# A change to a kernel

A Trainium2 kernel in raw Bass for eight cores. Each change is traced through the code before it is run; then its result is given, and at the end why.

## The inputs

From the reference program:

~~~python
D_MODEL = 1024
BATCH = 16
SEQ = 2048
DEPTH = 2
DEC_BATCH = 128
DEC_SEQ = 8
PAST_LEN = 16384
PAGE_SIZE = 128
N_HEADS = 8
N_KV_HEADS = 2
HEAD_DIM = 64
GQA_GROUP = N_HEADS // N_KV_HEADS
ATTN_WIDTH = N_HEADS * HEAD_DIM
KV_WIDTH = N_KV_HEADS * HEAD_DIM
POOL_WINDOWS = (2, 4, 8, 16)
POOL_WIDTH = D_MODEL - ATTN_WIDTH
POOL_GROUP = POOL_WIDTH // len(POOL_WINDOWS)
POOL_HIST = max(POOL_WINDOWS) - 1
MIX_WIDTH = ATTN_WIDTH + POOL_WIDTH
IN_WIDTH = ATTN_WIDTH + 2 * KV_WIDTH + POOL_WIDTH
WINDOW = 128
BLOCK = WINDOW
ROT_DIM = HEAD_DIM // 4
ROPE_THETA = 500000.0
D_FF = 4 * D_MODEL
N_META = 16
RMS_EPS = 1e-5
kernel_name = "hymba_pool_swa_sink_hybrid_step"
def setup_inputs(seed: int = 0) -> dict:
    key = jax.random.key(seed)
    ks = jax.random.split(key, 17)
    n = lambda k, s, sc=1.0: jax.random.normal(k, s, jnp.float32) * sc
    return {
        "x_prompt": n(ks[0], (BATCH, SEQ, D_MODEL)),
        "x_sample": n(ks[1], (DEC_BATCH, DEC_SEQ, D_MODEL)),
        "cache_k": n(ks[2], (DEPTH, DEC_BATCH, WINDOW, N_KV_HEADS, HEAD_DIM)),
        "cache_v": n(ks[3], (DEPTH, DEC_BATCH, WINDOW, N_KV_HEADS, HEAD_DIM)),
        "state_pool": n(ks[4], (DEPTH, DEC_BATCH, POOL_HIST, POOL_WIDTH)),
        "meta_tokens": n(ks[5], (N_META, D_MODEL)),
        "ln1": 1.0 + n(ks[6], (DEPTH, D_MODEL), 0.02),
        "w_in": n(ks[7], (DEPTH, D_MODEL, IN_WIDTH), D_MODEL ** -0.5),
        "attn_sinks": n(ks[8], (DEPTH, N_HEADS), 0.5),
        "pool_w": n(ks[9], (DEPTH, len(POOL_WINDOWS), POOL_GROUP, POOL_GROUP), POOL_GROUP ** -0.5),
        "pool_scale": 1.0 + n(ks[10], (DEPTH, POOL_WIDTH), 0.1),
        "w_out": n(ks[11], (DEPTH, MIX_WIDTH, D_MODEL), MIX_WIDTH ** -0.5),
        "ln2": 1.0 + n(ks[12], (DEPTH, D_MODEL), 0.02),
        "w_up": n(ks[13], (DEPTH, D_MODEL, D_FF), D_MODEL ** -0.5),
        "w_down": n(ks[14], (DEPTH, D_FF, D_MODEL), D_FF ** -0.5),
        "ln_f": 1.0 + n(ks[15], (D_MODEL,), 0.02),
    }
~~~

## The kernel

This version passes the check below. Parts that the changes do not touch are left out, as marked.

~~~python
import contextlib
import numpy as np
import ml_dtypes
import concourse.bass as bass
import concourse.mybir as mybir
from concourse.bass_utils import run_bass_kernel_spmd
F32 = mybir.dt.float32
BF16 = mybir.dt.bfloat16
AF = mybir.ActivationFunctionType
ALU = mybir.AluOpType
AX = mybir.AxisListType
D = 1024
L = 2
# ... lines 14 to 17 left out
SCALE = 0.125
EPS = 1e-5
# ... lines 20 to 27 left out
class Buf:
    def __init__(self, name):
        self.name = name
        self.writers = []
        self.gen_base = []
        self.readers = []
        self.sem = None
        self.cnt = 0
        self.excl = False
# ... lines 37 to 39 left out
class Sched:
# ... lines 41 to 44 left out
    def op(self, eng, fn, reads=(), writes=(), pwrites=(), dma=0, sembuf=None, cost=None, nbytes=0, after=()):
        o = Op()
        o.eng, o.fn, o.dma, o.ndma, o.sembuf = eng, fn, bool(dma), dma, sembuf
# ... lines 48 to 51 left out
        o.cost = (cost if cost is not None else DEFAULT_COST[eng], nbytes)
# ... lines 53 to 74 left out
        for b in writes:
            b.writers = [o.idx]
            b.gen_base = [o.idx]
            b.readers = []
        for b in pwrites:
            b.writers.append(o.idx)
        return o.idx
# ... lines 82 to 88 stand in the diff
    n = len(ops)
    succ = [[] for _ in range(n)]
    indeg = [0] * n
    for o in ops:
        indeg[o.idx] = len(o.deps)
        for d in o.deps:
            succ[d].append(o.idx)
    ready_t = [0.0] * n
    pend = {e: set() for e in ENGS}
    for o in ops:
# ... lines 99 to 105 stand in the diff
        best = None
        for e in ENGS:
            if not pend[e]:
                continue
            tfree = eng_free[e]
            cand = min((max(tfree, ready_t[i]), ops[i].cls, i) for i in pend[e])
            k2 = (cand[0], cand[2])
            if best is None or k2 < best[0]:
                best = (k2, e)
        (st, idx), e = best
        pend[e].discard(idx)
        o = ops[idx]
# ... lines 118 to 125 stand in the diff
            eng_free[e] = fin
        o.start, o.end = st, fin
        order[e].append(idx)
        done += 1
        for s_ in succ[idx]:
# ... lines 131 to 137 left out
def lower(nc, sched, stack, final_bufs):
# ... lines 139 to 150 left out
    for e in ENGS:
        for idx in order[e]:
# ... lines 153 to 159 left out
            elif o.has_dep:
                key = (o.eng, o.epoch)
                if key not in esem:
                    esem[key] = newsem("e_%s_%d" % key)
# ... lines 164 to 203 left out
    return np.asarray(a, dtype=np.float32).astype(ml_dtypes.bfloat16)
def make_consts():
# ... lines 206 to 220 left out
    for T in range(4):
# ... lines 222 to 231 left out
    for g, w in enumerate(WINS):
        own = ((t - tp >= 0) & (t - tp < w)).astype(np.float32) / w - (tp == t)
# ... lines 234 to 242 left out
        s_, i_ = t // 8, t % 8
        so = ((sp_ == s_) & (i_ - ip_ >= 0) & (i_ - ip_ < w)).astype(np.float32) / w - (tp == t)
        B[12 + g] = so
        for hh in range(2):
# ... lines 247 to 255 left out
    for ti in range(18):
# ... lines 257 to 270 left out
class Banks:
    def __init__(self, free):
        self.free = list(free)
    def take(self, n):
        if len(self.free) < n:
            return None
        got, self.free = self.free[:n], self.free[n:]
        return got
# ... lines 279 to 286 left out
    def give(self, *banks):
        self.free.extend(banks)
def build_program():
    nc = bass.Bass("TRN2", target_bir_lowering=False)
    dt_in = lambda n, s, d=F32: nc.dram_tensor(n, list(s), d, kind="ExternalInput").ap()
# ... lines 292 to 296 left out
    ck = dt_in("ck", [L, 16, 128, 128])
    cv = dt_in("cv", [L, 16, 128, 128])
    stp = dt_in("stp", [L, 16, 15, 512])
    w_in = dt_in("w_in", [L, D, 1280])
    w_out = dt_in("w_out", [L, D, D])
# ... lines 302 to 304 left out
    gbc = dt_in("gbc", [L, 2, 128, D])
    pscale = dt_in("pscale", [128, L * 4])
    sinkb = dt_in("sinkb", [128, L * 8])
    sinkc = dt_in("sinkc", [128, L * 2])
    lnf = dt_in("lnf", [128, D])
    ident_d = dt_in("ident", [128, 128], BF16)
    masks_d = dt_in("masks", [128, 7, 256], BF16)
    bmat_d = dt_in("bmat", [128, 28, 128], BF16)
# ... lines 313 to 326 left out
    S = Sched()
    stack = contextlib.ExitStack()
    allbufs = []
    def sb(name, shape, dt=F32):
        t = stack.enter_context(nc.sbuf_tensor("s_" + name, list(shape), dt))
        b = Buf(name)
        allbufs.append(b)
        return t, b
    def sbn(name, n, shape, dt=F32):
        ts, bs = [], []
        for i in range(n):
            t, b = sb("%s%d" % (name, i), shape, dt)
            ts.append(t)
            bs.append(b)
        return ts, bs
    h_t, h_b = sbn("h", NSLOT, [128, D])
    xn2T_t, _ = sbn("xn2T", 2, [128, 8, 512], BF16)
    xn2T_b = [[Buf("xn2T_%d_%d" % (q, j)) for j in range(4)] for q in range(2)]
# ... lines 345 to 351 stand in the diff
    ident_t, ident_b = sb("ident", [128, 128], BF16)
    masks_t, masks_b = sb("masks", [128, 7, 256], BF16)
    bmat_t, bmat_b = sb("bmat", [128, 28, 128], BF16)
    rope_t, rope_b = sb("rope", [128, 18, 32])
    lnf_t, lnf_b = sb("lnf", [128, D])
    g_t, g_b = sbn("gbc", 2, [128, D])
    pscale_t, pscale_b = sb("pscale", [128, L * 4])
    sinkb_t, sinkb_b = sb("sinkb", [128, L * 8])
    sinkc_t, sinkc_b = sb("sinkc", [128, L * 2])
    eps_t, eps_b = sb("eps", [128, 1])
    xhat_t, xhat_b = sbn("xhat", 2, [128, D], BF16)
    xnT_t, xnT_b = sbn("xnT", 2, [128, 8, 128], BF16)
# ... lines 364 to 371 stand in the diff
    mix_t, mix_b = sbn("mixT", 2, [128, 8, 128], BF16)
    d_t, d_b = sb("dbf", [128, 4, 128], BF16)
    st_t, st_b = sbn("stat", 8, [128, 64])
    st_b2 = [Buf("statb%d" % i) for i in range(8)]
    st_b3 = [Buf("statc%d" % i) for i in range(8)]
    st_g = [[[Buf("statg%d_%d_%d" % (i, g, k)) for k in range(3)] for g in range(2)] for i in range(8)]
# ... lines 378 to 385 stand in the diff
    ps_t = [ps_all[:, i, :] for i in range(8)]
    ps_b = [Buf("ps%d" % i) for i in range(8)]
    for b in ps_b:
        b.excl = True
    UPB, DNB = (0, 1), (2, 3)
    banks = Banks((4, 5, 6, 7))
# ... lines 392 to 404 left out
    def dmas(eng, pairs, reads=(), writes=(), sembuf=None, after=()):
        def fn(e):
            return [e.dma_start(out=o, in_=i) for (o, i) in pairs]
        return S.op(eng, fn, reads=reads, writes=writes, dma=len(pairs), sembuf=sembuf, after=after,
                    cost=(0.1 if eng == "sp" else 1.0) * len(pairs), nbytes=sum(max(_nbytes(o), _nbytes(i)) for (o, i) in pairs))
    def dma(eng, out, in_, reads=(), writes=(), sembuf=None, after=()):
        return dmas(eng, [(out, in_)], reads=reads, writes=writes, sembuf=sembuf, after=after)
    def act(fn, reads, writes, pw=(), cost=None):
        return S.op("act", fn, reads=reads, writes=writes, pwrites=pw, cost=cost)
    def dve(fn, reads, writes, pw=(), cost=None):
        return S.op("dve", fn, reads=reads, writes=writes, pwrites=pw, cost=cost)
    def pe(fn, reads, writes, pw=(), cost=None):
        return S.op("pe", fn, reads=reads, writes=writes, pwrites=pw, cost=cost)
# ... lines 418 to 423 left out
    first_pe = []
    preloaded = set()
    def load_x(l, ti, hs):
        early = [first_pe[-2]] if l == 0 and 2 <= len(first_pe) < 8 else []
        if l == 1:
            dma("sp", h_t[hs][:], hs_d[ti], reads=[hs_db[ti]], writes=[h_b[hs]], sembuf=h_b[hs])
        elif ti == 0:
            dve(lambda e: e.memset(h_t[hs][:], 0.0), [], [h_b[hs]])
            dma("sp", h_t[hs][112:128, :], meta, writes=[h_b[hs]], sembuf=h_b[hs])
        elif ti == 33:
            dma("sp", h_t[hs][:], x_s, writes=[h_b[hs]], sembuf=h_b[hs])
        else:
            seq, r = divmod(ti - 1, 16)
            dma("sp", h_t[hs][:], x_p[seq, r * 128:(r + 1) * 128, :], writes=[h_b[hs]], sembuf=h_b[hs], after=early)
    def load_att_weights(l):
        dma("sp", g_t[0][:], gbc[l, 0], writes=[g_b[0]], sembuf=g_b[0])
        if l == 0:
            dma("pool", win_t[:], w_in[l].rearrange("(k p) n -> p k n", p=128), writes=[win_b], sembuf=win_b)
            dma("pool", pw_t[:], pool_w[l].rearrange("g c e -> c g e"), writes=[pw_b], sembuf=pw_b)
            dma("pool", wout_t[:], w_out[l].rearrange("(k p) n -> p k n", p=128), writes=[wout_b], sembuf=wout_b)
        else:
# ... lines 445 to 451 stand in the diff
        return w_dn[l][p * 512:(p + 1) * 512, :].rearrange("(c p) n -> p c n", p=128)
    converts = [(win_d.rearrange("p (k n) -> p k n", k=8), w_in[1].rearrange("(k p) n -> p k n", p=128), win_db),
                (wout_d.rearrange("p (k n) -> p k n", k=8), w_out[1].rearrange("(k p) n -> p k n", p=128), wout_db)]
    for p_ in range(NPIECE):
        converts.append((up_d[1, p_].rearrange("p (k n) -> p k n", k=8), up_src(1, p_), up_db[1][p_]))
        converts.append((dn_d[1, p_].rearrange("p (c n) -> p c n", c=4), dn_src(1, p_), dn_db[1][p_]))
    n_cvt = [0]
    def convert_next():
# ... lines 460 to 467 left out
        dma("pool", out, in_, writes=[db, cvt_b[i % 2]], sembuf=cvt_b[i % 2], after=[last])
    SEQ_M = [(l, m) for l in range(L) for m in range(len(MACROS[l]))]
    def load_up(gp):
# ... lines 471 to 476 left out
        if l == 0 and m < 2:
            dma("pool", wup_t[s][:], up_src(l, p), writes=[wup_b[s]], sembuf=wup_b[s])
            if m == 1:
                dma("sp", up_d[l, p], flat, reads=[wup_b[s]], writes=[up_db[l][p]], sembuf=wst_b[0][s])
        else:
            dma("pool", flat, up_d[l, p], reads=[up_db[l][p]], writes=[wup_b[s]], sembuf=wup_b[s])
    def load_dn(gp):
# ... lines 484 to 489 left out
        if l == 0 and m < 2:
            dma("pool", wdn_t[s][:], dn_src(l, p), writes=[wdn_b[s]], sembuf=wdn_b[s])
            if m == 1:
                dma("sp", dn_d[l, p], flat, reads=[wdn_b[s]], writes=[dn_db[l][p]], sembuf=wst_b[1][s])
# ... lines 494 to 501 left out
        return dict(kind="prompt", seq=seq, r=r, rope=1 + r, mask=(1 if r == 0 else 0))
# ... lines 503 to 506 left out
    def prev_slot(ti):
        info = tile_info(ti)
# ... lines 509 to 512 left out
    def stat_i(par):
        k = "stat%d" % par
        i = 4 * par + cnt[k] % 4
        cnt[k] += 1
        return i
    def norm_T(hs, gi, dstT, dstT_b, par, bank):
        i = stat_i(par)
        sT, sB = st_t[i], st_b[i]
# ... lines 521 to 533 left out
            return r
        t_op = pe(tr, [xhb, ident_b], [ps_b[bank]], cost=0.45)
        if gi == 0:
            first_pe.append(t_op)
        act(lambda e: e.activation(out=dstT[:, 0:4, :], in_=trps[:, 0:512].rearrange("p (k t) -> p k t", k=4), func=AF.Copy),
# ... lines 539 to 552 stand in the diff
        while True:
            bk = banks.take(1)
            if bk:
# ... lines 556 to 561 stand in the diff
            if len(banks.free) >= 3:
                pair = banks.take_adjacent()
                if pair:
                    break
            yield False
# ... lines 567 to 579 left out
        qk, qkb = qk_t[par], qk_b[par]
# ... lines 581 to 584 left out
        ri = info["rope"]
# ... lines 586 to 596 left out
        if is_out:
# ... lines 598 to 603 left out
            if kind == "prompt":
                sq = info["seq"]
                dmas("sp", [(nkp[l, sq], kvf_t[:, 0:128]), (nvp[l, sq], kvf_t[:, 128:256])], reads=[kvf_b], sembuf=kvf_b)
                dma("sp", npp[l, sq], uf_t[113:128, :], reads=[uf_b], sembuf=uf_b)
            else:
# ... lines 609 to 612 left out
                dmas("sp", pairs, reads=[kvf_b], sembuf=kvf_b)
                dmas("sp", [(nps[l, s_, 7:15, :], uf_t[8 * s_:8 * s_ + 8, :]) for s_ in range(16)], reads=[uf_b], sembuf=uf_b)
        banks.give(bq, bk_, bu)
        yield True
        while True:
            bk = banks.take(2)
            if bk:
                break
            yield False
# ... lines 622 to 647 stand in the diff
        mix, mixb = mix_t[par], mix_b[par]
        hist_t, hist_b = P_t[par][:, 4:8, :].rearrange("p h s -> p (h s)").rearrange("p (a f) -> p a f", a=2), P_bg[par][1]
        kcT_t, kcT_b = PT_t[par][0:64, 4:8, :, :].rearrange("p h f t -> p (h f t)").rearrange("p (j k t) -> p j k t", j=4, k=2), PT_bg[par][1]
        if kind == "sample":
            dmas("pool", [(hist_t[0:120, hh, :], stp[l, 8 * hh:8 * hh + 8].rearrange("s r f -> (s r) f")) for hh in range(2)],
                 writes=[hist_b], sembuf=hist_b)
        while True:
            bk = banks.take(2)
# ... lines 656 to 659 left out
        def poolB(e):
            r = None
            for g in range(4):
                uo = vu_own[:, 128 + g * 128:128 + (g + 1) * 128]
                dst = ps_t[bdT][:, g * 128:(g + 1) * 128]
# ... lines 665 to 695 left out
        asb = a_t[par]
        if kind != "sample":
            ps_slot = prev_slot(ti)
            if ps_slot is None:
                kT_prev, kT_prev_b, vu_prev, vu_prev_b = kT_own, kT_own_b, vu_own, vu_own_b
            else:
                kT_prev, kT_prev_b = kT_t[ps_slot], kT_b[ps_slot]
                vu_prev, vu_prev_b = vu_t[ps_slot], vu_b[ps_slot]
            P, PT = P_t[par], PT_t[par]
# ... lines 705 to 727 stand in the diff
                                                     op0=ALU.mult, op1=ALU.max),
                    [Ba, sinkb_b], [Ba], cost=0.17)
                dve(lambda e: e.tensor_scalar(out=sT[:, 16 + c0:16 + c1], in0=sT[:, 8 + c0:8 + c1], scalar1=-1.0, scalar2=None, op0=ALU.mult),
                    [Ba], [Ba], cost=0.17)
            def st_exp(g, ba, bb_):
                Ba, Bb, Bc = sG[g]
# ... lines 734 to 742 stand in the diff
                dve(lambda e: e.tensor_tensor(out=sT[:, 32 + c0:32 + c1], in0=sinkb_t[:, l * 8 + c0:l * 8 + c1], in1=sT[:, 16 + c0:16 + c1], op=ALU.add),
                    [Ba, sinkb_b], [Bc], cost=0.17)
                act(lambda e: e.activation(out=sT[:, 40 + c0:40 + c1], in_=sT[:, 32 + c0:32 + c1], func=AF.Exp), [Bc], [Bc], cost=0.23)
                dve(lambda e: e.tensor_tensor(out=sT[:, 48 + c0:48 + c1], in0=sT[:, 40 + c0:40 + c1], in1=sT[:, 24 + c0:24 + c1], op=ALU.add), [Bc, Bb], [Bc], cost=0.17)
                dve(lambda e: e.reciprocal(out=sT[:, 56 + c0:56 + c1], in_=sT[:, 48 + c0:48 + c1]), [Bc], [Bc], cost=0.18)
            def st_pt(g, bpt):
                ptps = ps_t[bpt].bitcast(BF16)
# ... lines 750 to 757 left out
                dst = PT[:, g * 4:(g + 1) * 4, :, :].rearrange("p h f t -> p (h f t)")
                if g == 0:
                    act(lambda e: e.activation(out=dst, in_=ptps[:, :], func=AF.Copy), [ps_b[bpt]], [PTg[g]], cost=1.05)
                else:
                    dve(lambda e: e.tensor_copy(out=dst, in_=ptps[:, :]), [ps_b[bpt]], [PTg[g]], cost=0.69)
            def st_pv(g, bpv):
                Bc = sG[g][2]
                def pv(e):
                    r = None
# ... lines 767 to 774 stand in the diff
                                              in0=ps_t[bpv][:, 0:256].rearrange("p (h d) -> p h d", h=4),
                                              in1=bcast_last(sT[:, 56 + g * 4:60 + g * 4], 64), op=ALU.mult), [ps_b[bpv], Bc], [ag[g]], cost=0.42)
            def st_at(g, baT):
                aTps = ps_t[baT].bitcast(BF16)
                def atr(e):
# ... lines 780 to 823 left out
            banks.give(b)
            yield True
            b, = yield from grab(1)
            st_at(1, b)
# ... lines 828 to 927 stand in the diff
                break
            yield False
        for hf, bo in enumerate(bk):
            def oproj(e, hf=hf, bo=bo):
# ... lines 932 to 940 left out
        while True:
            bk = banks.take(1)
# ... lines 943 to 951 left out
    def att_phase(q):
# ... lines 953 to 957 left out
        while nxt < len(tiles) or inflight:
            if nxt < len(tiles) and len(inflight) < 2 and (not inflight or inflight[-1][1] >= LAG):
# ... lines 960 to 964 left out
                par = 1 - inflight[0][2] if inflight else 0
# ... lines 966 to 972 left out
    def mlp_phase(q):
        l, m = SEQ_M[q]
        tiles = MACROS[l][m]
        nt = len(tiles)
        n = nt * 128
        x2, x2b = xn2T_t[q % 2], xn2T_b[q % 2]
        def up(p, fc):
# ... lines 980 to 986 stand in the diff
                    r = e.matmul(ps_t[bk][:, 0:n], lhsT=wup_t[s][:, k, fc * 128:(fc + 1) * 128],
                                 rhs=x2[:, k, 0:n], start=(k == 0), stop=(k == 7))
                return r
            pe(mm, [wup_b[s]] + [x2b[j] for j in range(nt)], [ps_b[bk]], cost=8 * (n / 2400.0 + 0.0025))
            act(lambda e: e.activation(out=r_t[ri][:, 0:n], in_=ps_t[bk][:, 0:n], func=AF.Relu), [ps_b[bk]], [r_b[ri]], cost=0.18 + n / 1210.0)
# ... lines 992 to 1008 left out
        for fc in range(4):
# ... lines 1010 to 1024 left out
    def finish(l, ti):
        hs = slot_of[(l, ti)]
        if l < L - 1:
            dma("sp", hs_d[ti], h_t[hs][:], reads=[h_b[hs]], writes=[hs_db[ti]], sembuf=h_b[hs])
            return
        info = tile_info(ti)
        par = ti % 2
        i = stat_i(par)
        sT, sB = st_t[i], st_b[i]
# ... lines 1034 to 1036 left out
        act(lambda e: e.activation(out=sT[:, 2:3], in_=sT[:, 1:2], func=AF.Exp, scale=-0.5), [sB], [sB], cost=0.21)
        if info["kind"] == "prompt":
            dst = y_p[info["seq"], info["r"] * 128:(info["r"] + 1) * 128, :]
        else:
            dst = y_s
# ... lines 1042 to 1059 stand in the diff
    att_phase(0)
    for q, (l, m) in enumerate(SEQ_M):
        S.epoch = q // 2
        S.cls = 0
        if q + 1 < len(SEQ_M):
# ... lines 1065 to 1068 left out
        S.cls = 1
        mlp_phase(q)
        if q == 4:
            dma("sp", lnf_t[:], lnf, writes=[lnf_b], sembuf=lnf_b, after=[first_pe[-1]])
        if m in (2, 3):
# ... lines 1074 to 1077 left out
            if l == 0:
                S.cls = 2
                dmas("sp", [(nks[la, :, 0:120, :], ck[la, :, 8:128, :]), (nvs[la, :, 0:120, :], cv[la, :, 8:128, :]),
                            (nps[la, :, 0:7, :], stp[la, :, 8:15, :])], sembuf=out_b, after=[last])
# ... lines 1082 to 1086 left out
def kernel(x_prompt, x_sample, cache_k, cache_v, state_pool, meta_tokens, ln1, w_in, attn_sinks,
# ... lines 1088 to 1090 left out
    meta_tokens, ln1, w_in, attn_sinks, pool_w, pool_scale, w_out, ln2, w_up, w_down, ln_f = map(
        f, (meta_tokens, ln1, w_in, attn_sinks, pool_w, pool_scale, w_out, ln2, w_up, w_down, ln_f))
    if "nc" not in _CACHE:
        _CACHE["nc"] = build_program()[0]
        _CACHE["consts"] = make_consts()
# ... lines 1096 to 1103 stand in the diff
    lnfb = np.broadcast_to(ln_f.reshape(1, D), (128, D))
    shared = {
        "meta": meta_tokens, "w_in": w_in, "w_out": w_out, "pool_w": pool_w, "w_up": w_up, "w_dn": w_down,
        "gbc": f(gbc), "pscale": f(psc), "sinkb": f(skb), "sinkc": f(skc), "lnf": f(lnfb),
        "ident": consts["ident"], "masks": consts["masks"], "bmat": consts["bmat"], "rope": consts["rope"],
# ... lines 1109 to 1129 left out
~~~

## The check

Each version is built for the chip and then run in the instruction-level simulator with its race detector on. The run must end, and the outputs must be finite and agree with the reference within bounds. A version can fail by a data race, a semaphore race, a deadlock, NaN or inf, wrong values, a read of memory that it has not written, or a refusal by the build. The simulator fills memory that was never written with NaN and refuses most reads of bytes that still belong to an earlier tile.

## Change 1, to the kernel above

~~~diff
--- before.py
+++ after.py
@@ -82,7 +82,7 @@
 def _skip_edge(od, o):
     return od.eng == "pe" and o.eng == "pe" and not od.dma and not o.dma
 ENGS = ("pe", "act", "dve", "pool", "sp")
-DMA_BW = 300e3
+DMA_BW = {"pool": 330e3, "sp": 200e3, "act": 200e3}
 HOP_LAT = 0.35
 SELF_LAT = 0.06
 def list_schedule(ops):
@@ -99,7 +99,7 @@
         if indeg[o.idx] == 0:
             pend[o.eng].add(o.idx)
     eng_free = {e: 0.0 for e in ENGS}
-    dma_free = 0.0
+    dma_free = {e: 0.0 for e in ENGS}
     order = {e: [] for e in ENGS}
     done = 0
     while done < n:
@@ -118,8 +118,8 @@
         c, nb = o.cost
         if o.dma:
             issue_end = st + c
-            dma_free = max(issue_end, dma_free) + nb / DMA_BW
-            fin = dma_free + 2.0
+            dma_free[e] = max(issue_end, dma_free[e]) + nb / DMA_BW[e]
+            fin = dma_free[e] + 2.0
             eng_free[e] = issue_end
         else:
             fin = st + c
@@ -345,7 +345,7 @@
     wup_t, wup_b = sbn("wup", 2, [128, 8, 512], BF16)
     wdn_t, wdn_b = sbn("wdn", 2, [128, 4, D], BF16)
     aT_t, aT_b = sbn("aT", 2, [128, 4, 512], BF16)
-    r_t, r_b = sbn("relu", 2, [128, 512])
+    r_t, r_b = sbn("relu", 1, [128, 512])
     win_t, win_b = sb("win", [128, 8, 1280], BF16)
     wout_t, wout_b = sb("wout", [128, 8, D], BF16)
     pw_t, pw_b = sb("pw", [128, 4, 128], BF16)
@@ -364,8 +364,10 @@
     qk_t, qk_b = sbn("qk", 2, [128, 640], BF16)
     rt_t, rt_b = sbn("ropet", 2, [128, 10, 16])
     vu_t, vu_b = sbn("vu", 5, [128, 640], BF16)
-    kT_t, kT_b = sbn("kT", 5, [64, 2, 128], BF16)
-    qT_t, qT_b = sbn("qT", 2, [64, 8, 128], BF16)
+    kT_t, kT_b = sbn("kT", 4, [128, 2, 128], BF16)
+    kTs_t, kTs_b = sb("kTs", [64, 2, 128], BF16)
+    qT_t, qT_b = sbn("qT", 2, [128, 4, 128], BF16)
+    qTs_t, qTs_b = sb("qTs", [64, 8, 128], BF16)
     P_t, _ = sbn("P", 2, [128, 8, 256], BF16)
     PT_t, _ = sbn("PT", 2, [128, 8, 2, 128], BF16)
     a_t, _ = sbn("a", 2, [128, 512], BF16)
@@ -378,8 +380,8 @@
     P_bg = [[Buf("Pg%d_%d" % (i, g)) for g in range(2)] for i in range(2)]
     PT_bg = [[Buf("PTg%d_%d" % (i, g)) for g in range(2)] for i in range(2)]
     a_bg = [[Buf("ag%d_%d" % (i, g)) for g in range(2)] for i in range(2)]
-    kc_t, kc_b = sb("kc", [128, 4, 128], BF16)
-    vc_t, vc_b = sb("vc", [128, 4, 128], BF16)
+    kc_t, kc_b = sbn("kc", 2, [128, 4, 128], BF16)
+    vc_t, vc_b = sbn("vc", 2, [128, 4, 128], BF16)
     uf_t, uf_b = sb("uf", [128, 512])
     kvf_t, kvf_b = d_t[:].rearrange("p g t -> p (g t)").bitcast(F32), d_b
     ps_all = stack.enter_context(nc.psum_tensor("ps_all", [128, 8, 512], F32))
@@ -445,7 +447,8 @@
             dma("pool", win_t[:].rearrange("p k n -> p (k n)"), win_d, reads=[win_db], writes=[win_b], sembuf=win_b)
             dma("pool", pw_t[:], pool_w[l].rearrange("g c e -> c g e"), writes=[pw_b], sembuf=pw_b)
             dma("pool", wout_t[:].rearrange("p k n -> p (k n)"), wout_d, reads=[wout_db], writes=[wout_b], sembuf=wout_b)
-        dma("sp", g_t[1][:], gbc[l, 1], writes=[g_b[1]], sembuf=g_b[1])
+        if l:
+            dma("sp", g_t[1][:], gbc[l, 1], writes=[g_b[1]], sembuf=g_b[1])
     def up_src(l, p):
         return w_up[l][:, p * 512:(p + 1) * 512].rearrange("(k p) n -> p k n", p=128)
     def dn_src(l, p):
@@ -539,14 +542,155 @@
             [ps_b[bank]], [], pw=[dstT_b], cost=0.6)
         dve(lambda e: e.tensor_copy(out=dstT[:, 4:8, :], in_=trps[:, 512:1024].rearrange("p (k t) -> p k t", k=4)),
             [ps_b[bank]], [], pw=[dstT_b], cost=0.43)
+    def lend(parent, child):
+        child.writers = sorted(set(parent.writers + parent.readers + parent.gen_base))
+        child.gen_base = list(child.writers)
+        child.readers = []
+    def give_back(parent, children):
+        for c in children:
+            parent.readers.extend(c.writers + c.readers + c.gen_base)
+    def sample_attention(l, par, qT, qTb, kT_own, kT_own_b, vu_own, vu_own_b, kcT_t, kcT_b, mix, mixb):
+        P, PT, asb = P_t[par], PT_t[par], a_t[par]
+        chains = [[None] * 2 for _ in range(4)]
+        own = []
+        for T in range(2):
+            for g in range(2):
+                c = dict(P=Buf("sP%d%d" % (T, g)), PT=Buf("sPT%d%d" % (T, g)), a=Buf("sa%d%d" % (T, g)), st=Buf("sst%d%d" % (T, g)),
+                         st2=Buf("sstb%d%d" % (T, g)), st3=Buf("sstc%d%d" % (T, g)), i=4 * par + 2 * T + g)
+                lend(P_bg[par][0], c["P"])
+                lend(PT_bg[par][0], c["PT"])
+                lend(a_bg[par][T], c["a"])
+                for k in ("st", "st2", "st3"):
+                    c[k].writers = sorted({x for b in stat_bufs(c["i"]) for x in b.writers + b.readers + b.gen_base})
+                    c[k].gen_base = list(c[k].writers)
+                own.append(c)
+                chains[T][g] = chains[T + 2][g] = c
+        for T in range(4):
+            kc, kcb, vc, vcb = kc_t[T % 2], kc_b[T % 2], vc_t[T % 2], vc_b[T % 2]
+            dma("pool", kc[:], ck[l, 4 * T:4 * T + 4].rearrange("s k f -> k s f"), writes=[kcb], sembuf=kcb)
+            dma("pool", vc[:], cv[l, 4 * T:4 * T + 4].rearrange("s k f -> k s f"), writes=[vcb], sembuf=vcb)
+            while True:
+                bk = banks.take(1)
+                if bk:
+                    break
+                yield False
+            bkc = bk[0]
+            kcTps = ps_t[bkc][:].bitcast(BF16)
+            def kctr(e, kcTps=kcTps, kc=kc):
+                r = None
+                for j_ in range(4):
+                    for kv in range(2):
+                        c = (j_ * 2 + kv) * 128
+                        r = e.transpose(out=kcTps[0:64, c:c + 128], in_=kc[:, j_, kv * 64:(kv + 1) * 64], identity=ident_t[:])
+                return r
+            pe(kctr, [kcb, ident_b], [ps_b[bkc]], cost=0.5)
+            act(lambda e, kcTps=kcTps: e.activation(out=kcT_t.rearrange("p j k t -> p (j k t)"), in_=kcTps[0:64, :], func=AF.Copy),
+                [ps_b[bkc]], [kcT_b], cost=1.05)
+            banks.give(bkc)
+            yield True
+            while True:
+                bk = banks.take(2)
+                if bk:
+                    break
+                yield False
+            G = range(2)
+            ch = chains[T]
+            sT = [st_t[ch[g]["i"]] for g in G]
+            sc = [sinkc_t[:, l * 2 + g:l * 2 + g + 1] for g in G]
+            sv = [ps_t[bk[g]][:, 0:256] for g in G]
+            pv = [ps_t[bk[g]][:, 256:320] for g in G]
+            ptps = [ps_t[bk[g]][:, 320:448].bitcast(BF16) for g in G]
+            aTs = [ps_t[bk[g]][:, 448:512].bitcast(BF16) for g in G]
+            pb = [ps_b[bk[g]] for g in G]
+            slot = [(T % 2) * 2 + g for g in G]
+            acol = [(T % 2) * 256 + g * 64 for g in G]
+            for g in G:
+                def sscores(e, g=g, T=T, bank=bk[g]):
+                    r = None
+                    for j_ in range(4):
+                        s_ = 4 * T + j_
+                        lt = qT[:].rearrange("p h t -> p (h t)")[:, (g * 16 + s_) * 32:(g * 16 + s_ + 1) * 32]
+                        e.matmul(ps_t[bank][32 * j_:32 * j_ + 32, 0:128], lhsT=lt, rhs=kcT_t[:, j_, g, :], start=True, stop=True,
+                                 tile_position=(0, 32 * j_))
+                        r = e.matmul(ps_t[bank][32 * j_:32 * j_ + 32, 128:256], lhsT=lt, rhs=kT_own[:, g, :], start=True, stop=True,
+                                     tile_position=(0, 32 * j_))
+                    return r
+                pe(sscores, [qTb, kcT_b, kT_own_b], [pb[g]], cost=0.5)
+            for g in G:
+                b1 = ch[g]["st"]
+                dve(lambda e, g=g, T=T: e.tensor_tensor(out=sv[g], in0=sv[g], in1=masks_t[:, 3 + T, :], op=ALU.add), [pb[g], masks_b], [pb[g]], cost=0.35)
+                dve(lambda e, g=g: e.tensor_reduce(out=sT[g][:, 0:1], in_=sv[g], axis=AX.X, op=ALU.max), [pb[g]], [b1], cost=0.35)
+                dve(lambda e, g=g: e.scalar_tensor_tensor(out=sT[g][:, 1:2], in0=sT[g][:, 0:1], scalar=SCALE, in1=sc[g], op0=ALU.mult, op1=ALU.max),
+                    [b1, sinkc_b], [b1], cost=0.17)
+                dve(lambda e, g=g: e.tensor_scalar(out=sT[g][:, 2:3], in0=sT[g][:, 1:2], scalar1=-1.0, scalar2=None, op0=ALU.mult), [b1], [b1], cost=0.17)
+            for g in G:
+                b1, b2, b3 = ch[g]["st"], ch[g]["st2"], ch[g]["st3"]
+                act(lambda e, g=g: e.activation(out=P[:, slot[g], :], in_=sv[g], func=AF.Exp, bias=sT[g][:, 2:3], scale=SCALE, accum_out=sT[g][:, 3:4]),
+                    [pb[g], b1], [b2, ch[g]["P"]], cost=0.68)
+                dve(lambda e, g=g: e.tensor_tensor(out=sT[g][:, 4:5], in0=sc[g], in1=sT[g][:, 2:3], op=ALU.add), [b1, sinkc_b], [b3], cost=0.17)
+                act(lambda e, g=g: e.activation(out=sT[g][:, 5:6], in_=sT[g][:, 4:5], func=AF.Exp), [b3], [b3], cost=0.22)
+                dve(lambda e, g=g: e.tensor_tensor(out=sT[g][:, 6:7], in0=sT[g][:, 5:6], in1=sT[g][:, 3:4], op=ALU.add), [b3, b2], [b3], cost=0.17)
+                dve(lambda e, g=g: e.reciprocal(out=sT[g][:, 7:8], in_=sT[g][:, 6:7]), [b3], [b3], cost=0.17)
+            for g in G:
+                def sptr(e, g=g):
+                    e.transpose(out=ptps[g][:, 0:128], in_=P[:, slot[g], 0:128], identity=ident_t[:])
+                    return e.transpose(out=ptps[g][:, 128:256], in_=P[:, slot[g], 128:256], identity=ident_t[:])
+                pe(sptr, [ch[g]["P"], ident_b], [pb[g]], cost=0.2)
+            for g in G:
+                act(lambda e, g=g: e.activation(out=PT[:, slot[g], :, :].rearrange("p f t -> p (f t)"), in_=ptps[g], func=AF.Copy), [pb[g]], [ch[g]["PT"]], cost=0.39)
+            for g in G:
+                def spv(e, g=g, vc=vc, bank=bk[g]):
+                    r = None
+                    for j_ in range(4):
+                        dst = ps_t[bank][32 * j_:32 * j_ + 32, 256:320]
+                        e.matmul(dst, lhsT=PT[:, slot[g], 0, 32 * j_:32 * j_ + 32], rhs=vc[:, j_, g * 64:(g + 1) * 64], start=True, stop=False,
+                                 tile_position=(0, 32 * j_))
+                        r = e.matmul(dst, lhsT=PT[:, slot[g], 1, 32 * j_:32 * j_ + 32], rhs=vu_own[:, g * 64:(g + 1) * 64], start=False, stop=True,
+                                     tile_position=(0, 32 * j_))
+                    return r
+                pe(spv, [ch[g]["PT"], vcb, vu_own_b], [pb[g]], cost=0.4)
+            for g in G:
+                dve(lambda e, g=g: e.tensor_scalar(out=asb[:, acol[g]:acol[g] + 64], in0=pv[g], scalar1=sT[g][:, 7:8], scalar2=None, op0=ALU.mult),
+                    [pb[g], ch[g]["st3"]], [ch[g]["a"]], cost=0.17)
+            for g in G:
+                def satr(e, g=g):
+                    return e.transpose(out=aTs[g][g * 64:g * 64 + 64, 0:128], in_=asb[:, acol[g]:acol[g] + 64], identity=ident_t[:],
+                                       tile_position=(0, 64 * g))
+                pe(satr, [ch[g]["a"], ident_b], [pb[g]], cost=0.2)
+            for g in G:
+                p0 = g * 64
+                src = aTs[g][p0:p0 + 64, 0:128].rearrange("p (j h i) -> p h j i", j=4, h=4)
+                dst = mix[p0:p0 + 64, 0:4, 32 * T:32 * T + 32].rearrange("p h (j i) -> p h j i", j=4)
+                if g == 0:
+                    act(lambda e, src=src, dst=dst: e.activation(out=dst, in_=src, func=AF.Copy), [pb[g]], [], pw=[mixb], cost=0.3)
+                else:
+                    dve(lambda e, src=src, dst=dst: e.tensor_copy(out=dst, in_=src), [pb[g]], [], pw=[mixb], cost=0.25)
+            banks.give(*bk)
+            yield True
+        give_back(P_bg[par][0], [c["P"] for c in own])
+        give_back(PT_bg[par][0], [c["PT"] for c in own])
+        for T in range(2):
+            give_back(a_bg[par][T], [c["a"] for c in own[2 * T:2 * T + 2]])
+        for c in own:
+            for b in stat_bufs(c["i"]):
+                give_back(b, [c["st"], c["st2"], c["st3"]])
+    def stat_bufs(i):
+        return [st_b[i], st_b2[i], st_b3[i]] + [st_g[i][g][k] for g in range(2) for k in range(3)]
     score_lock = [None]
+    def load_rest():
+        dma("sp", masks_t[:], masks_d, writes=[masks_b], after=[first_pe[0]], sembuf=masks_b)
+        dma("sp", bmat_t[:], bmat_d, writes=[bmat_b], after=[first_pe[0]], sembuf=bmat_b)
+        dma("sp", pscale_t[:], pscale, writes=[pscale_b], after=[first_pe[0]], sembuf=pscale_b)
+        dma("sp", sinkb_t[:], sinkb, writes=[sinkb_b], after=[first_pe[0]], sembuf=sinkb_b)
+        dma("sp", sinkc_t[:], sinkc, writes=[sinkc_b], after=[first_pe[0]], sembuf=sinkc_b)
+        dma("sp", g_t[1][:], gbc[0, 1], writes=[g_b[1]], after=[first_pe[0]], sembuf=g_b[1])
     def att_tile(l, ti, hs, par, q, j):
         info = tile_info(ti)
         kind = info["kind"]
         kv_only = kind == "meta" and l == L - 1
         rs_ = ring_slot(ti) if kind != "sample" else 4
         vu_own, vu_own_b = vu_t[rs_], vu_b[rs_]
-        kT_own, kT_own_b = kT_t[rs_], kT_b[rs_]
+        kT_own, kT_own_b = (kT_t[rs_], kT_b[rs_]) if kind != "sample" else (kTs_t, kTs_b)
         xnT, xnTb = xnT_t[par], xnT_b[par]
         if l or ti not in preloaded:
             load_x(l, ti, hs)
@@ -556,6 +700,8 @@
                 break
             yield False
         norm_T(hs, 0, xnT, xnTb, par, bk[0])
+        if l == 0 and ti == 0:
+            load_rest()
         banks.give(*bk)
         yield True
         while True:
@@ -622,26 +768,38 @@
         bqT, bkT = bk
         qTps = ps_t[bqT][:].bitcast(BF16)
         kTps = ps_t[bkT][:].bitcast(BF16)
+        sample = kind == "sample"
         def qktr(e):
             r = None
-            if not kv_only:
+            if sample:
                 for hh in range(8):
                     r = e.transpose(out=qTps[0:64, hh * 128:(hh + 1) * 128], in_=qk[:, hh * 64:(hh + 1) * 64], identity=ident_t[:])
-            for kv in range(2):
-                r = e.transpose(out=kTps[0:64, kv * 128:(kv + 1) * 128], in_=qk[:, 512 + kv * 64:512 + (kv + 1) * 64], identity=ident_t[:])
-            return r
-        pe(qktr, [qkb, ident_b], [ps_b[bqT], ps_b[bkT]], cost=0.56)
-        qT, qTb = qT_t[par], qT_b[par]
-        dve(lambda e: e.tensor_copy(out=kT_own[:].rearrange("p h t -> p (h t)"), in_=kTps[0:64, 0:256]), [ps_b[bkT]], [kT_own_b], cost=0.3)
+                for kv in range(2):
+                    r = e.transpose(out=kTps[0:64, kv * 128:(kv + 1) * 128], in_=qk[:, 512 + kv * 64:512 + (kv + 1) * 64], identity=ident_t[:])
+                return r
+            if not kv_only:
+                for c in range(4):
+                    r = e.transpose(out=qTps[:, c * 128:(c + 1) * 128], in_=qk[:, c * 128:(c + 1) * 128], identity=ident_t[:])
+            return e.transpose(out=kTps[:, 0:128], in_=qk[:, 512:640], identity=ident_t[:])
+        pe(qktr, [qkb, ident_b], [ps_b[bqT], ps_b[bkT]], cost=0.56 if sample else 0.3)
+        if sample:
+            qT, qTb = qTs_t, qTs_b
+            dve(lambda e: e.tensor_copy(out=kT_own[:].rearrange("p h t -> p (h t)"), in_=kTps[0:64, 0:256]), [ps_b[bkT]], [kT_own_b], cost=0.3)
+        else:
+            qT, qTb = qT_t[par], qT_b[par]
+            for hh in range(2):
+                p0 = hh * 64
+                dve(lambda e, hh=hh, p0=p0: e.tensor_copy(out=kT_own[p0:p0 + 64, hh, :], in_=kTps[p0:p0 + 64, 0:128]),
+                    [ps_b[bkT]], [], pw=[kT_own_b], cost=0.2)
         if kv_only:
             banks.give(bqT, bkT)
             yield True
             return
         if kind != "sample":
-            act(lambda e: e.activation(out=qT[:].rearrange("p h t -> p (h t)"), in_=qTps[0:64, :], func=AF.Copy), [ps_b[bqT]], [qTb], cost=1.03)
+            act(lambda e: e.activation(out=qT[:].rearrange("p c t -> p (c t)"), in_=qTps[:, 0:512], func=AF.Copy), [ps_b[bqT]], [qTb], cost=0.6)
         else:
             for g in range(2):
-                src = qTps[0:64, g * 512:(g + 1) * 512].rearrange("p (h s i) -> p h s i", h=4, s=16)
+                src = qTps[0:64, :].rearrange("p (h g s i) -> p g h s i", h=4, g=2, s=16)[:, g]
                 dst = qT[:].rearrange("p h t -> p (h t)")[:, g * 512:(g + 1) * 512].rearrange("p (s h i) -> p h s i", s=16, h=4)
                 dve(lambda e, src=src, dst=dst: e.tensor_copy(out=dst, in_=src), [ps_b[bqT]], [qTb], cost=0.6)
         banks.give(bqT, bkT)
@@ -705,23 +863,23 @@
             Pg, PTg, ag = P_bg[par], PT_bg[par], a_bg[par]
             si = stat_i(par)
             sT, sG = st_t[si], st_g[si]
-            mask2d = masks_t[:, info["mask"], :]
+            mask3d = masks_t[:, info["mask"], :].rearrange("p (s k) -> p s k", s=2)
+            mask4d = mask3d.unsqueeze(2).to_broadcast([128, 2, 2, 128])
             def st_scores(g, ba, bb_):
                 Ba = sG[g][0]
                 def scores(e):
                     r = None
-                    for h4 in range(4):
-                        bank = ps_t[ba] if h4 < 2 else ps_t[bb_]
-                        o = (h4 % 2) * 256
-                        e.matmul(bank[:, o:o + 128], lhsT=qT[:, g * 4 + h4, :], rhs=kT_prev[:, g, :], start=True, stop=False)
-                        e.matmul(bank[:, o + 128:o + 256], lhsT=qT[:, g * 4 + h4, :], rhs=kT_own[:, g, :], start=False, stop=False)
-                        r = e.matmul(bank[:, o:o + 256], lhsT=ident_t[:], rhs=mask2d, start=False, stop=True)
+                    for pr, bk in ((0, ba), (1, bb_)):
+                        lhs = qT[:, g * 2 + pr, :]
+                        e.matmul(ps_t[bk][:].rearrange("p (s h k) -> p s h k", s=2, h=2), lhsT=ident_t[:], rhs=mask4d, start=True, stop=False)
+                        e.matmul(ps_t[bk][:, 0:256], lhsT=lhs, rhs=kT_prev[:].rearrange("p h k -> p (h k)"), start=False, stop=False)
+                        r = e.matmul(ps_t[bk][:, 256:512], lhsT=lhs, rhs=kT_own[:].rearrange("p h k -> p (h k)"), start=False, stop=True)
                     return r
-                pe(scores, [qTb, kT_prev_b, kT_own_b, ident_b, masks_b], [ps_b[ba], ps_b[bb_]], cost=1.75)
+                pe(scores, [qTb, kT_prev_b, kT_own_b, ident_b, masks_b], [ps_b[ba], ps_b[bb_]], cost=0.88)
                 for hf, bk in ((0, ba), (1, bb_)):
-                    v3 = ps_t[bk][:].rearrange("p (h s) -> p h s", h=2)
+                    v4 = ps_t[bk][:].rearrange("p (s h k) -> p h s k", s=2, h=2)
                     cc0 = g * 4 + hf * 2
-                    dve(lambda e, v3=v3, cc0=cc0: e.tensor_reduce(out=sT[:, cc0:cc0 + 2], in_=v3, axis=AX.X, op=ALU.max),
+                    dve(lambda e, v4=v4, cc0=cc0: e.tensor_reduce(out=sT[:, cc0:cc0 + 2], in_=v4, axis=AX.XY, op=ALU.max),
                         [ps_b[bk]], [], pw=[Ba], cost=0.69)
                 c0, c1 = g * 4, g * 4 + 4
                 dve(lambda e: e.scalar_tensor_tensor(out=sT[:, 8 + c0:8 + c1], in0=sT[:, c0:c1], scalar=SCALE, in1=sinkb_t[:, l * 8 + c0:l * 8 + c1],
@@ -734,9 +892,9 @@
                 c0, c1 = g * 4, g * 4 + 4
                 for h4 in range(4):
                     bk = ba if h4 < 2 else bb_
-                    o = (h4 % 2) * 256
                     hh = g * 4 + h4
-                    act(lambda e, bk=bk, o=o, hh=hh: e.activation(out=P[:, hh, :], in_=ps_t[bk][:, o:o + 256], func=AF.Exp,
+                    v3 = ps_t[bk][:].rearrange("p (s h k) -> p h s k", s=2, h=2)[:, h4 % 2]
+                    act(lambda e, v3=v3, hh=hh: e.activation(out=P[:, hh, :].rearrange("p (s k) -> p s k", s=2), in_=v3, func=AF.Exp,
                                                                    bias=sT[:, 16 + hh:17 + hh], scale=SCALE,
                                                                    accum_out=sT[:, 24 + hh:25 + hh]),
                         [ps_b[bk], Ba], [], pw=[Pg[g], Bb], cost=0.62)
@@ -767,8 +925,8 @@
                     for h4 in range(4):
                         hh = g * 4 + h4
                         dst = ps_t[bpv][:, h4 * 64:(h4 + 1) * 64]
-                        e.matmul(dst, lhsT=PT[:, hh, 0, :], rhs=vu_prev[:, g * 64:(g + 1) * 64], start=True, stop=False)
-                        r = e.matmul(dst, lhsT=PT[:, hh, 1, :], rhs=vu_own[:, g * 64:(g + 1) * 64], start=False, stop=True)
+                        e.matmul(dst, lhsT=PT[:, hh, 0, :], rhs=vu_prev[:, (hh % 2) * 64:(hh % 2 + 1) * 64], start=True, stop=False)
+                        r = e.matmul(dst, lhsT=PT[:, hh, 1, :], rhs=vu_own[:, (hh % 2) * 64:(hh % 2 + 1) * 64], start=False, stop=True)
                     return r
                 pe(pv, [PTg[g], vu_prev_b, vu_own_b], [ps_b[bpv]], cost=0.25)
                 dve(lambda e: e.tensor_tensor(out=asb[:, g * 256:(g + 1) * 256].rearrange("p (h d) -> p h d", h=4),
@@ -828,100 +986,7 @@
             banks.give(b)
             yield True
         else:
-            for T in range(4):
-                dma("pool", kc_t[:], ck[l, 4 * T:4 * T + 4].rearrange("s k f -> k s f"), writes=[kc_b], sembuf=kc_b)
-                dma("pool", vc_t[:], cv[l, 4 * T:4 * T + 4].rearrange("s k f -> k s f"), writes=[vc_b], sembuf=vc_b)
-                while True:
-                    bk = banks.take(1)
-                    if bk:
-                        break
-                    yield False
-                bkc = bk[0]
-                kcTps = ps_t[bkc][:].bitcast(BF16)
-                def kctr(e, kcTps=kcTps):
-                    r = None
-                    for j_ in range(4):
-                        for kv in range(2):
-                            c = (j_ * 2 + kv) * 128
-                            r = e.transpose(out=kcTps[0:64, c:c + 128], in_=kc_t[:, j_, kv * 64:(kv + 1) * 64], identity=ident_t[:])
-                    return r
-                pe(kctr, [kc_b, ident_b], [ps_b[bkc]], cost=0.5)
-                act(lambda e, kcTps=kcTps: e.activation(out=kcT_t.rearrange("p j k t -> p (j k t)"), in_=kcTps[0:64, :], func=AF.Copy),
-                    [ps_b[bkc]], [kcT_b], cost=1.05)
-                banks.give(bkc)
-                yield True
-                for g in range(2):
-                    while True:
-                        bk = banks.take(3)
-                        if bk:
-                            break
-                        yield False
-                    sbk, bpt, bsv = bk
-                    si = stat_i(par)
-                    sT, sB, sB2, sB3 = st_t[si], st_b[si], st_b2[si], st_b3[si]
-                    P, Pb = P_t[par], P_bg[par][0]
-                    PT, PTb = PT_t[par], PT_bg[par][0]
-                    def sscores(e, T=T, g=g, sbk=sbk):
-                        r = None
-                        for j_ in range(4):
-                            s = 4 * T + j_
-                            lt = qT[:].rearrange("p h t -> p (h t)")[:, (g * 16 + s) * 32:(g * 16 + s + 1) * 32]
-                            e.matmul(ps_t[sbk][32 * j_:32 * j_ + 32, 0:128], lhsT=lt, rhs=kcT_t[:, j_, g, :], start=True, stop=True,
-                                     tile_position=(0, 32 * j_))
-                            r = e.matmul(ps_t[sbk][32 * j_:32 * j_ + 32, 128:256], lhsT=lt, rhs=kT_own[:, g, :], start=True, stop=True,
-                                         tile_position=(0, 32 * j_))
-                        return r
-                    pe(sscores, [qTb, kcT_b, kT_own_b], [ps_b[sbk]], cost=0.5)
-                    sv = ps_t[sbk][:, 0:256]
-                    dve(lambda e, sv=sv, T=T: e.tensor_tensor(out=sv, in0=sv, in1=masks_t[:, 3 + T, :], op=ALU.add),
-                        [ps_b[sbk], masks_b], [ps_b[sbk]])
-                    dve(lambda e, sv=sv, sT=sT: e.tensor_reduce(out=sT[:, 0:1], in_=sv, axis=AX.X, op=ALU.max), [ps_b[sbk]], [sB])
-                    sc = sinkc_t[:, l * 2 + g:l * 2 + g + 1]
-                    dve(lambda e, sT=sT, sc=sc: e.scalar_tensor_tensor(out=sT[:, 1:2], in0=sT[:, 0:1], scalar=SCALE, in1=sc,
-                                                                       op0=ALU.mult, op1=ALU.max), [sB, sinkc_b], [sB])
-                    dve(lambda e, sT=sT: e.tensor_scalar(out=sT[:, 2:3], in0=sT[:, 1:2], scalar1=-1.0, scalar2=None, op0=ALU.mult), [sB], [sB])
-                    act(lambda e, sv=sv, sT=sT, P=P, g=g: e.activation(out=P[:, g, :], in_=sv, func=AF.Exp, bias=sT[:, 2:3], scale=SCALE,
-                                                                       accum_out=sT[:, 3:4]), [ps_b[sbk], sB], [sB2], pw=[Pb])
-                    dve(lambda e, sT=sT, sc=sc: e.tensor_tensor(out=sT[:, 4:5], in0=sc, in1=sT[:, 2:3], op=ALU.add), [sB, sinkc_b], [sB3])
-                    act(lambda e, sT=sT: e.activation(out=sT[:, 5:6], in_=sT[:, 4:5], func=AF.Exp), [sB3], [sB3])
-                    dve(lambda e, sT=sT: e.tensor_tensor(out=sT[:, 6:7], in0=sT[:, 5:6], in1=sT[:, 3:4], op=ALU.add), [sB3, sB2], [sB3])
-                    dve(lambda e, sT=sT: e.reciprocal(out=sT[:, 7:8], in_=sT[:, 6:7]), [sB3], [sB3])
-                    ptps = ps_t[bpt][:].bitcast(BF16)
-                    def sptr(e, P=P, ptps=ptps, g=g):
-                        e.transpose(out=ptps[:, 0:128], in_=P[:, g, 0:128], identity=ident_t[:])
-                        return e.transpose(out=ptps[:, 128:256], in_=P[:, g, 128:256], identity=ident_t[:])
-                    pe(sptr, [Pb, ident_b], [ps_b[bpt]], cost=0.2)
-                    act(lambda e, PT=PT, ptps=ptps, g=g: e.activation(out=PT[:, g, :, :].rearrange("p f t -> p (f t)"), in_=ptps[:, 0:256], func=AF.Copy),
-                        [ps_b[bpt]], [], pw=[PTb])
-                    def spv(e, PT=PT, g=g, bsv=bsv):
-                        r = None
-                        for j_ in range(4):
-                            dst = ps_t[bsv][32 * j_:32 * j_ + 32, 0:64]
-                            e.matmul(dst, lhsT=PT[:, g, 0, 32 * j_:32 * j_ + 32], rhs=vc_t[:, j_, g * 64:(g + 1) * 64], start=True, stop=False,
-                                     tile_position=(0, 32 * j_))
-                            r = e.matmul(dst, lhsT=PT[:, g, 1, 32 * j_:32 * j_ + 32], rhs=vu_own[:, g * 64:(g + 1) * 64], start=False, stop=True,
-                                         tile_position=(0, 32 * j_))
-                        return r
-                    pe(spv, [PTb, vc_b, vu_own_b], [ps_b[bsv]], cost=0.4)
-                    asbb = a_bg[par][0]
-                    dve(lambda e, sT=sT, g=g, bsv=bsv: e.tensor_scalar(out=asb[:, g * 64:(g + 1) * 64], in0=ps_t[bsv][:, 0:64], scalar1=sT[:, 7:8], scalar2=None, op0=ALU.mult),
-                        [ps_b[bsv], sB3], [], pw=[asbb])
-                    aTs = ps_t[bpt][:].bitcast(BF16)
-                    def satr(e, aTs=aTs, g=g):
-                        e.transpose(out=aTs[0:64, 0:128], in_=asb[:, g * 64:(g + 1) * 64], identity=ident_t[:])
-                        return e.transpose(out=aTs[64:128, 0:128], in_=asb[:, g * 64:(g + 1) * 64], identity=ident_t[:], tile_position=(0, 64))
-                    pe(satr, [asbb, ident_b], [ps_b[bpt]], cost=0.2)
-                    for h4 in range(4):
-                        p0 = 0 if h4 % 2 == 0 else 64
-                        c = g * 2 + h4 // 2
-                        src = aTs[p0:p0 + 64, 0:128].rearrange("p (j h i) -> p j h i", j=4, h=4)[:, :, h4, :]
-                        dst = mix[p0:p0 + 64, c, 32 * T:32 * T + 32].rearrange("p (j i) -> p j i", j=4)
-                        if h4 < 2:
-                            act(lambda e, src=src, dst=dst: e.activation(out=dst, in_=src, func=AF.Copy), [ps_b[bpt]], [], pw=[mixb], cost=0.25)
-                        else:
-                            dve(lambda e, src=src, dst=dst: e.tensor_copy(out=dst, in_=src), [ps_b[bpt]], [], pw=[mixb], cost=0.2)
-                    banks.give(sbk, bpt, bsv)
-                    yield True
+            yield from sample_attention(l, par, qT, qTb, kT_own, kT_own_b, vu_own, vu_own_b, kcT_t, kcT_b, mix, mixb)
         while True:
             bk = banks.take(2)
             if bk:
@@ -980,7 +1045,7 @@
             gp = q * NPIECE + p
             s, bk = gp % 2, UPB[fc % 2]
             aT, aTb = aT_t[gp % 2], aT_b[gp % 2]
-            ri = fc % 2
+            ri = 0
             def mm(e):
                 r = None
                 for k in range(8):
@@ -1042,18 +1107,15 @@
         dve(lambda e: e.scalar_tensor_tensor(out=h_t[hs][:], in0=h_t[hs][:], scalar=sT[:, 2:3], in1=lnf_t[:], op0=ALU.mult, op1=ALU.mult),
             [h_b[hs], sB, lnf_b], [h_b[hs]], cost=1.29)
         dma("sp", dst, h_t[hs][:], reads=[h_b[hs]], sembuf=h_b[hs])
+    load_x(0, 0, 0)
     dma("sp", ident_t[:], ident_d, writes=[ident_b], sembuf=ident_b)
-    dve(lambda e: e.memset(eps_t[:], EPS), [], [eps_b])
-    load_x(0, 0, 0)
-    load_att_weights(0)
     load_x(0, 1, 1)
     preloaded.update((0, 1))
+    load_att_weights(0)
     dma("sp", rope_t[:], rope_d, writes=[rope_b], sembuf=rope_b)
-    dma("sp", masks_t[:], masks_d, writes=[masks_b], sembuf=masks_b)
-    dma("sp", bmat_t[:], bmat_d, writes=[bmat_b], sembuf=bmat_b)
-    dma("sp", pscale_t[:], pscale, writes=[pscale_b], sembuf=pscale_b)
-    dma("sp", sinkb_t[:], sinkb, writes=[sinkb_b], sembuf=sinkb_b)
-    dma("sp", sinkc_t[:], sinkc, writes=[sinkc_b], sembuf=sinkc_b)
+    dve(lambda e: e.memset(eps_t[:], EPS), [], [eps_b])
+    for i in range(4):
+        dve(lambda e, i=i: e.memset(kT_t[i][:].rearrange("p h k -> p (h k)"), 0.0), [], [kT_b[i]])
     for gp in range(2):
         load_up(gp)
         load_dn(gp)
@@ -1096,8 +1158,12 @@
     nc = _CACHE["nc"]
     consts = _CACHE["consts"]
     gbc = np.broadcast_to(np.stack([ln1, ln2], 1).reshape(L, 2, 1, D), (L, 2, 128, D))
+    heads = np.array([g * 4 + c for c in range(4) for g in range(2)])
+    hcols = (heads[:, None] * 64 + np.arange(64)[None, :]).reshape(-1)
+    w_in = f(np.concatenate([w_in[:, :, hcols], w_in[:, :, 512:]], 2))
+    w_out = f(np.concatenate([w_out[:, hcols, :], w_out[:, 512:, :]], 1))
     psc = pool_scale.reshape(L, 4, 128).transpose(2, 0, 1).reshape(128, L * 4)
-    skb = np.broadcast_to(attn_sinks.reshape(1, L * 8), (128, L * 8))
+    skb = np.broadcast_to(attn_sinks[:, heads].reshape(1, L * 8), (128, L * 8))
     rows = np.arange(128)
     h4 = (rows // 8) % 4
     skc = np.stack([attn_sinks[l, kv * 4 + h4] for l in range(L) for kv in range(2)], axis=1)
~~~

### Trace

1. Hunks in order.
   - `DMA_BW` and `dma_free` become dicts keyed by engine.
   - `relu` goes from 2 buffers to 1, and `ri = 0`.
   - `kT` becomes 4 x [128,2,128], with a separate `kTs`. `qT` becomes 2 x [128,4,128], with a separate `qTs`.
   - `kc` and `vc` are doubled.
   - The `g_t[1]` load at layer 0 moves to `load_rest`, together with masks, bmat, pscale, sinkb and sinkc, all after `first_pe[0]`.
   - New `lend`, `give_back`, `sample_attention` and `stat_bufs`.
   - q/k transposes for prompt tiles go to 128 partitions, with k copied as block-diagonal halves.
   - Prompt scores: one broadcast mask matmul, then two 256-column matmuls. The max, exp and PV indices follow.
   - The old sample loop is removed. The prologue is reordered and `kT_t[0..3]` are zeroed.
   - On the host, head columns of `w_in`, rows of `w_out` and `sinkb` are permuted.

2. Scheduler. `(st, idx), e = best` binds `e` before `dma_free[e]` is used. The printed DMA calls use "sp" and "pool", both keys of `DMA_BW`. This changes only estimated times and the order; the dependency lists still fix the waits. Closed.

3. Space per partition. relu: -2048. kT: 5x512 = 2560 before, 4x512 + 512 = 2560 after. qT: 2x2048 = 4096 before, 2x1024 + 2048 = 4096 after. kc and vc: +1024 each. The net is 0 bytes. Closed.

4. Host permutation. `heads` = 0,4,1,5,2,6,3,7, so position 2c+g holds head g*4+c. Pair c stands in one 128-column chunk: kv head 0 on partitions 0-63, kv head 1 on 64-127. `kT_own[p0:p0+64, hh, :]` fills block (0,0) for hh=0 and block (64,1) for hh=1. The other two blocks are zero from `memset(kT_t[i]...)`, which is a writer of `kT_b[i]`, so q.k per pair gives two separate heads. PV uses `hh % 2` as kv head, `sinkb` uses `[:, heads]`, and `w_out` uses `hcols`. All agree.

5. Prompt scores in PSUM. `mask4d` is [128,2,2,128], 512 columns, with `start=True` on the whole 2 KiB bank. The next two matmuls with `start=False` add to columns 0:256 and 256:512. Do columns 0:256 suffer from having no `stop=True`? The Trainium skill, on the PSUM page, says last_mm acts like flag 0. The head index `h4 % 2` in `v3` and the `p h s k` view with `AX.XY` match layout (s h k). Closed as to values.

6. Ring slots. `kT_t` has indices 0..3 and the sample tile uses `kTs_t`. The body of `ring_slot` is left out, but the old code reserved index 4 for the sample. The k copies into `kT_t` are now `pw` only, and `norm_T` likewise writes `dstT` by `pw` only. The dependency rule for `pwrites` is in omitted lines, so this step settles nothing against the change.

7. `load_rest` is emitted after tile 0's `norm_T`, so `first_pe[0]` exists. Its buffers are first used later in the tile code: masks in scores, `g_t[1]` in the second norm. The new names have their writers emitted first. Closed.

8. `sample_attention`, declared dependencies. The children cover P and PT slots 0..3, columns 0-127 of each half of `a`, and stat slots 4*par..4*par+3. Hist and kcT stay in slots 4..7 under group 1. For T=0 the chain slots are 0,1; T=1: 2,3; T=2: 0,1; T=3: 2,3. As declared, this is consistent. One bank per g holds scores 0:256, pv 256:320, ptps 320:448 and aTs 448:512, which fills 512 words and does not overlap.

9. When are the closures evaluated? `S.op` stores `fn` in `o.fn`. `list_schedule` decides `order[e]` afterwards from the complete op list, and `lower` walks `for idx in order[e]`. The engine handle is a parameter of `fn`, and the order is known only then, so `fn` runs after the whole generator has finished. The old loop accordingly bound `sv=sv, sT=sT, T=T, ptps=ptps, sbk=sbk`.

10. What do the new closures bind? `lambda e, g=g: e.tensor_reduce(out=sT[g][:, 0:1], in_=sv[g], ...)` binds only `g`. The names `sT`, `sc`, `sv`, `pv`, `ptps`, `aTs`, `slot` and `acol` are locals reassigned in every trip of `for T in range(4)`. At lowering they all hold the values of T=3. The `bank=bk[g]` default, `vc=vc`, and `src`/`dst` of the last copy are bound early. (`sc` is the same in each trip.)

11. Bank numbers by hand with the free list a,b,c,d and no other tile. T=0: the kc step takes a and returns it, leaving b,c,d,a, and the pair is b,c. T=1: kc takes d, and the pair is a,b. T=2: kc takes c, and the pair is d,a. T=3: kc takes b, and the pair is c,d. So at T=0, g=1, `sscores` writes bank c, but the vector add through `sv[1]` reads and writes bank d. Its dependency list names `pb[1]`, which is c.

12. Is anything else ordering that access to d? At T=1 `kctr` writes bank d on the tensor engine, with dependencies only on `kcb`, `ident_b` and `ps_b[d]`. The T=0 vector op is not in `ps_b[d]`'s history, because it declared c. No edge connects them. The Trainium skill's PSUM page says two engines on one bank and quadrant at once is a collision, and that the guard must be by bank. If another tile changes the rotation, the bank names change, but agreement of all trips would be needed to hide this.

13. The same in SBUF, independent of banks. At lowering `slot` = [2,3] for every trip. T=0's `sptr` on the tensor engine reads `P[:, 2, :]` under child `sP00`. T=1's exp on the scalar engine writes `P[:, 2, :]` under child `sP10`. For g=0 the pairs b and a differ, and the T=1 chain reaches back to T=0 by `kcT_b`, through `sscores`, and by bank a, to T=0's kc step, and both of these precede `sptr`. Thus the read by `sptr` at T=0 and the write at T=1 have no order. PT slots 2,3 have the same hole between T=0's `spv` and T=1's scalar copy.

14. Values would be wrong as well. At T=0, g=1, the final copy reads bank c at 448:512 through a bound `src`, while `satr` wrote `aTs[1]` in bank d. Scores of T=0 in b,c are not what the add and exp read. Stale bits there could even decode as NaN.

15. Weighing. The space, head layout, mask broadcast and zeroed kT blocks close. The late-bound lists in `sample_attention` break every trip but the last: accesses land in banks and slots that the dependency lists do not name. With the race detector on, the unordered PE, DVE and ACT accesses of steps 12 and 13 are expected to be reported before outputs are compared. Wrong values, or NaN from stale PSUM, rank next. The forecast is a data race.

Verdict before the run: it fails with a data race (chance of passing: 4 in 100).

### Result

The version failed with a data race.

~~~text
PsumBankConflict: PSUM bank conflict (core 0): Activation READ(ps_all) and the earlier DVE READ(ps_all) both use PSUM bank 5, partitions 0-31, and nothing orders them: the earlier instruction is DVE instruction #460 and engine Activation is only synchronized with DVE instructions through #456.
Prior Instruction I-27349 : DVE TensorReduce out=[dt.float32@s_stat6_set:[[64, 128], [1, 1]]] in=[dt.float32@ps_all_set+2560:[[4096, 128], [1, 256]]] op=AluOpType.max axis=AxisListType.X  update:S[e_dve_1]++1
Current Instruction I-21005 : ACT Activation out=[dt.bfloat16@s_dbf_set:[[512, 128], [1, 512]]] in=[dt.float32@ps_all_set+2560:[[4096, 128], [1, 512]], 0, 1, 0] func=ActivationFunctionType.Copy  update:S[e_act_1]++1
~~~

## Trying a fix

Step 10 found it: `tensor_reduce` takes `sv[0]` and `sT[0]` late, so every odd- and even-`T` trip reduces bank 5 (offset 2560) into `s_stat6`, the last trip's slot at `par` 1. The `s_dbf` copy on that bank owes no wait to a reduce declared elsewhere.

~~~diff
--- before.py
+++ after.py
@@ -566,5 +566,5 @@
                 own.append(c)
                 chains[T][g] = chains[T + 2][g] = c
-        for T in range(4):
+        def trip(T):
             kc, kcb, vc, vcb = kc_t[T % 2], kc_b[T % 2], vc_t[T % 2], vc_b[T % 2]
             dma("pool", kc[:], ck[l, 4 * T:4 * T + 4].rearrange("s k f -> k s f"), writes=[kcb], sembuf=kcb)
@@ -668,4 +668,6 @@
             banks.give(*bk)
             yield True
+        for T in range(4):
+            yield from trip(T)
         give_back(P_bg[par][0], [c["P"] for c in own])
         give_back(PT_bg[par][0], [c["PT"] for c in own])
~~~

Each call of `trip` owns its `sT`, `sv`, `pv`, `ptps`, `aTs`, `slot` and `acol`, so every stored closure keeps the bank and slots its dependency list names. The yields, bank takes, emission order and space stay as they were. The head permutation and the four regions of one bank close by hand. What remains is the left-out rule for `pwrites`, now the only writes of `kT_b` per tile, and any value error that the race hid. Chance of passing: 84 in 100.

The patched version passed the check.

The run confirms that giving each trip its own scope cures the fault; the patched version was not run on a chip. The patch adds no wait and gives up no overlap and no part of the change: bank takes, yields and emission order stay as they were. The printed code shows no second place to mend. The pass supports the left-out rule for `pwrites` without proving it, and no run tested the other hunks alone.

## Why change 1 failed

The deciding rule is Python's late binding, seen in the code: a stored callback looks up a reassigned local when it runs, whereas a dependency list is evaluated when the op is recorded. Before the change, default arguments kept the two equal. The Trainium skill's PSUM page has colliding ScalarE and VectorE reads raise `PSUM_COLLISION` and return wrong data. A chip would be harmed when they overlap, and the misdirected operands corrupt values regardless.

The trace in hindsight. The forecast was right. Step 10 decided it, resting on step 9, whose view of `lower` includes left-out lines; the result supports it. Step 14 is false in "Scores of T=0 in b,c are not what the add and exp read": with step 11's recount, late `sv[0]` is bank c, so g=0 reads c, which holds g=1's scores; only b goes unread. Step 13's "have no order" was not proven: no printed dependency orders the pair, but queue order could. The collision of step 12 (tensor engine, bank d) and step 13's SBUF pair were not reported. The wrong values of step 14 were not seen, since the run stopped at the race; the patched version has neither fault. Step 6 rested on left-out lines and stays unjudged beyond the patched version's pass.

To carry over. When deferred callbacks are created in a Python loop, check that every local they read that is reassigned before they run is bound for each trip, for example by a default or a function scope, and that the captured banks and slots equal those in the dependency lists.
